# A change to a kernel

A Trainium2 kernel in Tile. Each change is traced through the code before it is run; then its result is given, and at the end why.

## The inputs

From the reference program:

~~~python
D_MODEL = 2048
BATCH = 1
SEQ = 256
DEPTH = 1
CHUNK = 64
Q_BLOCK = 128
D_PLE = 256
EPS = 1e-6
POOL_WIDTH = D_MODEL // 2
POOL_WINDOWS = (2, 4, 8, 16)
POOL_GROUPS = len(POOL_WINDOWS)
POOL_GROUP_WIDTH = POOL_WIDTH // POOL_GROUPS
V_HEAD = 128
MLA_HEADS = (D_MODEL // 2) // V_HEAD
MLA_WIDTH = MLA_HEADS * V_HEAD
QK_NOPE = 128
QK_ROPE = 64
QK_HEAD = QK_NOPE + QK_ROPE
Q_LORA = 512
KV_LORA = 512
ROPE_THETA = 10000.0
MIX_WIDTH = POOL_WIDTH + MLA_WIDTH
IN_COLS = POOL_WIDTH + Q_LORA + KV_LORA + QK_ROPE
PEER_HEADS = 8
PEER_NKEYS = 128
PEER_EXPERTS = PEER_NKEYS * PEER_NKEYS
PEER_DKEY = 256
PEER_HALF = PEER_DKEY // 2
PEER_TOPK = 16
PEER_TOK_BLOCK = 128
kernel_name = "hybrid_pool_mla_peer_ple"
_drawn_inputs = setup_inputs
def setup_inputs(seed: int = 0) -> dict:
    key = jax.random.key(seed)
    ks = jax.random.split(key, 24)
    f32 = jnp.float32
    def nrm(k, shape, scale):
        return jax.random.normal(k, shape, f32) * scale
    def gain(k, n):
        return 1.0 + 0.02 * jax.random.normal(k, (DEPTH, n), f32)
    x = jax.random.normal(ks[0], (BATCH, SEQ, D_MODEL), f32)
    p = jax.random.normal(ks[1], (DEPTH, BATCH, SEQ, D_PLE), f32)
    offs = jax.random.randint(ks[2], (BATCH, 1), 0, 4096, dtype=jnp.int32)
    positions = offs + jnp.arange(SEQ, dtype=jnp.int32)[None, :]
    return {
        "x": x,
        "p": p,
        "positions": positions,
        "mix_norm_gain": gain(ks[3], D_MODEL),
        "w_in": nrm(ks[4], (DEPTH, D_MODEL, IN_COLS), D_MODEL ** -0.5),
        "w_pool": nrm(ks[5], (DEPTH, POOL_GROUPS, POOL_GROUP_WIDTH, POOL_GROUP_WIDTH), POOL_GROUP_WIDTH ** -0.5),
        "pool_scale": 1.0 + 0.1 * jax.random.normal(ks[6], (DEPTH, POOL_WIDTH), f32),
        "q_lat_gain": gain(ks[7], Q_LORA),
        "kv_lat_gain": gain(ks[8], KV_LORA),
        "w_uq": nrm(ks[9], (DEPTH, Q_LORA, MLA_HEADS * QK_HEAD), Q_LORA ** -0.5),
        "w_ukv": nrm(ks[10], (DEPTH, KV_LORA, MLA_HEADS * (QK_NOPE + V_HEAD)), KV_LORA ** -0.5),
        "q_norm_gain": gain(ks[11], QK_HEAD),
        "k_norm_gain": gain(ks[12], QK_HEAD),
        "w_out": nrm(ks[13], (DEPTH, MIX_WIDTH, D_MODEL), MIX_WIDTH ** -0.5),
        "ffn_norm_gain": gain(ks[14], D_MODEL),
        "w_pq": nrm(ks[15], (DEPTH, D_MODEL, PEER_HEADS * PEER_DKEY), D_MODEL ** -0.5),
        "sub_k1": nrm(ks[16], (DEPTH, PEER_HEADS, PEER_NKEYS, PEER_HALF), PEER_HALF ** -0.5),
        "sub_k2": nrm(ks[17], (DEPTH, PEER_HEADS, PEER_NKEYS, PEER_HALF), PEER_HALF ** -0.5),
        "expert_u": nrm(ks[18], (DEPTH, PEER_EXPERTS, D_MODEL), D_MODEL ** -0.5),
        "expert_v": nrm(ks[19], (DEPTH, PEER_EXPERTS, D_MODEL), PEER_HEADS ** -0.5),
        "ple_norm_gain": gain(ks[20], D_MODEL),
        "w_ple_gate": nrm(ks[21], (DEPTH, D_MODEL, D_MODEL), D_MODEL ** -0.5),
        "w_ple_proj": nrm(ks[22], (DEPTH, D_PLE, D_MODEL), D_PLE ** -0.5),
    }
def setup_inputs(seed=0):
    import zlib
    import numpy as np
    out = dict(_drawn_inputs(seed))
    spreads = {}
    factors = {'mix_norm_gain': 3.13,
     'q_lat_gain': 8.0,
     'kv_lat_gain': 6.905,
     'q_norm_gain': 8.0,
     'k_norm_gain': 7.628,
     'ffn_norm_gain': 14.696,
     'ple_norm_gain': 64.0}
    for name, (base, spread) in spreads.items():
        noise = np.random.default_rng([zlib.crc32(name.encode()), seed]).standard_normal(out[name].shape)
        drawn = base * np.exp(spread * noise) if base else spread * noise
        out[name] = __import__('jax').numpy.asarray(drawn.astype(out[name].dtype))
    for name, factor in factors.items():
        out[name] = (out[name] * factor).astype(out[name].dtype)
    return out
~~~

## The kernel

This version passes the check below. Parts that the changes do not touch are left out, as marked.

~~~python
from collections import deque
import numpy as np
import concourse.bass as bass
import concourse.tile as tile
from concourse import mybir
F32 = mybir.dt.float32
F32R = mybir.dt.float32r
BF16 = mybir.dt.bfloat16
I32 = mybir.dt.int32
U32 = mybir.dt.uint32
AF = mybir.ActivationFunctionType
OP = mybir.AluOpType
AX = mybir.AxisListType
PSUM = bass.MemoryType.PSUM
DRAM = bass.MemoryType.DRAM
P = 128
T = 256
D = 2048
KT = D // P
EPS = 1e-6
NH = 8
NE = 128
# ... lines 23 to 37 stand in the diff
ROPE_THETA = 10000.0
class Feed:
    def __init__(self, nc, pool, units, loads=2, splits=2, on_pool=()):
        self.nc, self.pool, self.units = nc, pool, units
        self.loads, self.splits, self.on_pool = loads, splits, on_pool
        self.raw = {}
        self.parts = [(u, i) for u, (_, cols, parts, _) in enumerate(units) for i in range(parts)]
        self.ready = deque()
        self.n_load = self.n_split = self.n_got = 0
        self.end = len(units)
    def load(self, upto):
        while self.n_load < min(upto + 1, self.end):
            src, cols, parts, by_part = self.units[self.n_load]
            if callable(src):
                self.raw[self.n_load] = src()
                self.n_load += 1
                continue
            raw = self.pool.tile([P, 2048], F32, name="raw", tag="raw")
            w = cols // parts
            if by_part:
                for i in range(parts):
                    self.nc.scalar.dma_start(raw[:, i * w:(i + 1) * w], src[:, i * w:(i + 1) * w])
            else:
                self.nc.sync.dma_start(raw[:, :cols], src)
            self.raw[self.n_load] = raw
            self.n_load += 1
    def split(self, upto):
        while self.n_split < min(upto + 1, len(self.parts)):
            u, i = self.parts[self.n_split]
            if u >= self.end:
                break
            self.load(u)
            _, cols, parts, _ = self.units[u]
            w = cols // parts
            r = self.raw[u][:, i * w:(i + 1) * w]
            hi = self.pool.tile([P, 1024], F32R, name="hi", tag="hi")
            lo = self.pool.tile([P, 1024], F32R, name="lo", tag="lo")
            self.nc.scalar.copy(hi[:, :w], r)
            eng = self.nc.gpsimd if self.n_split in self.on_pool else self.nc.vector
            eng.tensor_tensor(lo[:, :w], r, hi[:, :w].bitcast(F32), op=OP.subtract)
            self.ready.append((hi[:, :w], lo[:, :w], w))
            self.n_split += 1
    def get(self):
        u, _ = self.parts[self.n_got]
        self.load(u + self.loads)
        self.split(self.n_got + self.splits)
        self.n_got += 1
        return self.ready.popleft()
def emit(tc, a):
    nc = tc.nc
    pe, act, dve, pool, sp = nc.tensor, nc.scalar, nc.vector, nc.gpsimd, nc.sync
    def f32(x):
        return x.bitcast(F32)
    def open_pool(**kw):
        cm = tc.tile_pool(bufs=1, **kw)
        return cm, cm.__enter__()
    def close(*cms):
        for cm in cms:
            cm.__exit__(None, None, None)
    const_cm, const = open_pool(name="const")
    strm_cm = tc.tile_pool(name="stream", bufs=3)
    strm = strm_cm.__enter__()
    ps_cm = tc.tile_pool(name="ps", bufs=8, space=PSUM)
    psp = ps_cm.__enter__()
    dram_cm, dramp = open_pool(name="dram", space=DRAM)
    coefD = dramp.tile([ROWS + 1, T], F32, name="coefD")
    flag = const.tile([1, 1], I32, name="flag")
    s2_cm, s2 = open_pool(name="s2")
    def bank():
        return psp.tile([P, 512], F32, name="bank", tag="bank")
    units = []
    def unit(src, cols=2048, parts=2, by_part=False):
        units.append((src, cols, parts, by_part))
    for g in range(4):
        unit(a["w_in_q"][g], parts=4 if g == 0 else 2, by_part=g == 0)
    for c in range(2):
        for g in range(4):
            unit(a["w_in_kv"][c, g], 1152)
    for c in range(3):
        unit(a["w_uq"][c])
# ... lines 118 to 130 left out
    order = [(1, i) for i in range(EARLY)]
    for j in range(NE):
        unit(a["U"][j])
        if START <= j < START + BETWEEN:
# ... lines 135 to 139 left out
    todo = [[0, CAPS[0] - 1], [EARLY, CAPS[1]], [0, CAPS[2]]]
    total = [n - k for k, n in todo]
    while any(k < n for k, n in todo):
        c = max(range(3), key=lambda c: (todo[c][1] - todo[c][0]) / total[c])
        order.append((c, todo[c][0]))
        todo[c][0] += 1
    order.append((0, CAPS[0] - 1))
# ... lines 147 to 151 left out
    feed_v = Feed(nc, strm, [(lambda c=c, i=i: vst["load"](c, i), D, 2, False) for c, i in order[BETWEEN:]], loads=3,
                  on_pool=ON_POOL)
    side = deque()
    def hook(n=1):
        for _ in range(n):
            if side:
                side.popleft()()
    def flush():
        while side:
            side.popleft()()
# ... lines 162 to 168 left out
    def split(hi, lo, src):
        act.copy(hi, src)
        dve.tensor_tensor(lo, src, f32(hi), op=OP.subtract)
    def evac_scaled(dst, ps, scale):
        act.activation(dst, ps, AF.Copy, scale=scale)
    def tok_mm(kts, n, lhs, psl, after=None, t_major=False):
        lh, ll = lhs
        kts = list(kts)
        i = 0
        part = 0
        while i < len(kts):
# ... lines 180 to 192 left out
            (after or hook)(*((part,) if after else ()))
# ... lines 194 to 208 left out
    h = [fr.tile([P, D], F32, name=f"h{t}") for t in range(2)]
    f1_cm, f1 = open_pool(name="front1")
    gx = f1.tile([P, 64 + T], F32, name="gx", tag="qkr", bufs=2)
    sp.dma_start(gx, a["gains_x0"])
    warm = f1.tile([P, 512], F32, name="warm", tag="junk", bufs=2)[:, 0:8]
# ... lines 214 to 219 left out
    def load_x(g):
        xr = f1.tile([P, 4, T], F32, name="xr", tag="xr", bufs=2)
# ... lines 222 to 242 left out
    def rsqrt_mean(dst, ss, n, tmp_pool):
        w = dst.shape[-1]
        v = tmp_pool.tile([P, 8], F32, name="rs_v", tag="rs_v", bufs=4)
        dve.tensor_scalar(v[:, :w], ss, 1.0 / n, EPS, op0=OP.mult, op1=OP.add)
        pool.tensor_tensor(dst, v[:, :w], nhalf[:, :w], op=OP.pow)
    zp = [f1.tile([P, 1024], F32, name=f"zp{t}", tag="zp", bufs=2) for t in range(2)]
# ... lines 249 to 252 left out
    def junk(n, dt=F32):
        return f1.tile([P, 512], F32, name="junk", tag="junk", bufs=2)[:, :n]
# ... lines 255 to 266 left out
    tok_mm(range(KT), 512, (xH, xL), psl, after=after_q)
# ... lines 268 to 279 left out
    zrow = f1.tile([P, 512], F32, name="zrow", tag="junk", bufs=2)[0:1, :T]
# ... lines 281 to 289 left out
    zl = [f1.tile([P, 1024], F32, name=f"zl{t}", tag="xr", bufs=2) for t in range(2)]
# ... lines 291 to 293 left out
    def x_norm():
        for t in range(2):
            dve.tensor_reduce(ss1[:, t:t + 1], ssx[:, t, :], axis=AX.X, op=OP.add)
        rsqrt_mean(rstd1, ss1, D, f1)
# ... lines 298 to 317 left out
    def tables(t):
# ... lines 319 to 333 left out
        sincos.append(sc)
    side.append(lambda: lat_stats(0))
    for cb in range(4):
        side.append(lambda cb=cb: lat_T(cb))
    side.append(lambda: tables(0))
    side.append(lambda: tables(1))
    for t in range(2):
        for q in (0, 2):
            side.append(lambda t=t, q=q: (x_stats(t, q), x_stats(t, q + 1)))
    side.append(x_norm)
# ... lines 344 to 357 left out
    for cb in range(4, 8):
        side.append(lambda cb=cb: lat_T(cb))
    lat_norm(0)
    side.append(lambda: (lat_stats(1), kr_stats()))
    side.append(lambda: lat_norm(1))
# ... lines 363 to 370 left out
    qrT = f1.tile([P, 4, T], F32, name="qrT", tag="xr", bufs=2)
    krT = f1.tile([P, 4, T], F32, name="krT", tag="xr", bufs=2)
# ... lines 373 to 376 left out
    qkr = [f1.tile([P, 2, NH, 64], F32, name=f"qkr{t}", tag="qkr", bufs=2) for t in range(2)]
# ... lines 378 to 411 left out
    def k_rot(t):
        kr1 = f1.tile([P, 1, 64], F32, name="krope", tag="krope", bufs=2)
# ... lines 414 to 417 left out
    for t in range(2):
        side.extend([lambda t=t: q_stats(t, 0), lambda t=t: q_stats(t, 1), lambda t=t: q_norm(t),
# ... lines 420 to 440 left out
    for t in range(2):
        side.extend([lambda t=t: k_stats(t, 0), lambda t=t: k_stats(t, 1), lambda t=t: k_norm(t),
                     lambda t=t: k_rot(t)])
    for j in range(4):
        for which in range(2):
            side.append(lambda j=j, which=which: (head_T(j, True, which), head_T(j, False, which)))
# ... lines 447 to 460 left out
    def scores(j):
        sb = []
        for i in range(2):
# ... lines 464 to 474 left out
            sb.append((o0, o1))
        pp = f1.tile([P, 768], F32, name="pp", tag="qkr", bufs=2)
        for i in range(2):
            mx = f1.tile([P, 2], F32, name="mx", tag="mx", bufs=4)
            sm = f1.tile([P, 2], F32, name="sm", tag="sm", bufs=4)
            softmax(sb[i][0], pp[:, 384 * i:384 * i + P], mx[:, 0:1], sm[:, 0:1])
            softmax(sb[i][1], pp[:, 384 * i + P:384 * (i + 1)], mx[:, 1:2], sm[:, 1:2])
        probs[j] = pp
    pTs = {}
    def probs_T(j):
        pp = probs.pop(j)
        for i in range(2):
            pt = bank()
            for b in range(3):
                pe.transpose(pt[:, b * P:(b + 1) * P], pp[:, 384 * i + b * P:384 * i + (b + 1) * P], ident)
# ... lines 490 to 492 left out
    def heads_out(j):
# ... lines 494 to 501 left out
        split(yH[:, 8 + 2 * j:10 + 2 * j, :].rearrange("p a b -> p (a b)"),
# ... lines 503 to 506 left out
    for c in range(8):
# ... lines 508 to 511 left out
        split(dH[:, c, :], dL[:, c, :], pt[:, :T])
# ... lines 513 to 529 left out
    def w_out_half(half, n, after=None):
# ... lines 531 to 535 left out
    for j in range(4):
        def after_heads(part, j=j):
            if part == 1:
                probs_T(j)
            elif part == 3:
# ... lines 541 to 547 left out
    gt_cm, gt = open_pool(name="gt", side="right")
# ... lines 549 to 561 left out
    sel_cm, sel = open_pool(name="sel", side="right")
# ... lines 563 to 570 left out
    hd = dramp.tile([2, P, D], F32, name="hd")
# ... lines 572 to 589 left out
    for n in range(4):
        w_out_half(1, n)
        if n < 3:
            side.extend([lambda n=n: h_T(n, 0), lambda n=n: h_T(n, 1), lambda n=n: h_stats(n)])
    flush()
    def h_end(step):
# ... lines 596 to 598 left out
        else:
# ... lines 600 to 603 left out
            rsqrt_mean(rstd2, ss2, D, f2)
    ones = f2.tile([P, P], F32, name="ones")
    pool.memset(ones, 1.0)
    def make_R():
        pt = bank()
        for t in range(2):
            dg = f2.tile([P, P], F32, name="dg", tag="dg", bufs=2)
# ... lines 611 to 613 left out
    def make_xn(kt):
        dve.tensor_tensor(hg[:, kt, :], hg[:, kt, :], R, op=OP.mult)
        split(xnH[:, kt, :], xnL[:, kt, :], hg[:, kt, :])
# ... lines 617 to 624 left out
    def top16(vals, idx, src, n):
        rest = sel.tile([P, 256], F32, name="rest", tag="rest", bufs=2)
# ... lines 627 to 633 left out
    def select_pairs(t, hh):
        cand = sel.tile([P, TOPK, TOPK], F32, name="cand", tag="cand", bufs=2)
# ... lines 636 to 644 left out
    def lookup(t, half, h0):
        hs = slice(h0, h0 + 4)
        eq = sel.tile([P, 4 * TOPK, TOPK], F32, name="eq", tag="eq", bufs=1)
# ... lines 648 to 654 left out
    def gates(t):
        g = sel.tile([P, NH, TOPK], F32, name="g", tag="g", bufs=2)
        sm = sel.tile([P, NH], F32, name="gsm", tag="gsm", bufs=2)
# ... lines 658 to 682 left out
    def key_scores(j):
# ... lines 684 to 689 left out
        if j % 4 == 3:
# ... lines 691 to 694 left out
            for hh in (h0, h0 + 1):
                for t in range(2):
                    side.extend([lambda t=t, hh=hh: select_keys(t, hh, 0), lambda t=t, hh=hh: select_keys(t, hh, 1),
                                 lambda t=t, hh=hh: select_pairs(t, hh)])
    for j in range(16):
        ps = bank()
        def after_pq(part, j=j):
            if j == 0:
                h_end(0)
            else:
                key_scores(j - 1)
                hook()
        feat_mm(hgH, hgL, ps, after_pq)
        qp = f2.tile([P, T], F32, name="qp", tag="qp", bufs=2)
# ... lines 709 to 712 left out
        elif j == 1:
# ... lines 714 to 716 left out
            if j >= 14:
                make_xn(j)
    st = {"tiles": 0, "groups": 0, "wk": None, "CB": None, "n_used": 0, "n_list": 0, "oh": deque(),
          "pace": 0.0, "vp": None, "asked": 0, "due": deque()}
    cms = {}
    onehots = {}
    def open_wk():
        close(sel_cm)
        cms["wk"], st["wk"] = open_pool(name="wk", side="right")
        cms["B"], pB = open_pool(name="actB", side="right")
        st["CB"] = pB.tile([P, 64, T], F32, name="CB")
    def pairs(x):
        return x.rearrange("p t (i c) -> p t i c", c=2)
    def group_hots(g):
        wk = st["wk"]
        onehots[g] = []
        sh = [P, 2, 64, 2]
        for u in range(2):
            tk = 4 * g + 2 * u
            oo = wk.tile([P, 4, 2, P], BF16, name="oo", tag="oo", bufs=3)
            m1 = wk.tile([P, 2, P], BF16, name="m1", tag="m1")
            cols = iotab.rearrange("p (i c) -> p i c", c=2)[:, None].to_broadcast(sh)
            dve.tensor_tensor(pairs(m1), cols, e1T[:, tk:tk + 2, None, :].to_broadcast(sh), op=OP.is_equal)
            dve.tensor_tensor(pairs(oo[:, 3]), cols, e2T[:, tk:tk + 2, None, :].to_broadcast(sh), op=OP.is_equal)
            for k in range(2):
                (pool if k else dve).tensor_tensor(pairs(oo[:, k]), pairs(m1),
                                                   gT[:, k, tk:tk + 2, None, :].to_broadcast(sh), op=OP.mult)
            for i in range(2):
                evac_scaled(oo[:, 2, i], m1[:, i], gT2[:, tk + i:tk + i + 1])
                onehots[g].append((oo[:, 3, i], [oo[:, k, i] for k in range(3)]))
    def group(g):
        pt = bank()
        for i, (o2, o1) in enumerate(onehots.pop(g)):
            for k in range(3):
                pe.matmul(pt[:, i * P:(i + 1) * P], o2, o1[k], start=(k == 0), stop=(k == 2))
        pv = pt.rearrange("p (t i) -> p i t", t=4)
        ts = slice(4 * g, 4 * g + 4)
        for C, base in ((CA, 0), (st["CB"], 64)):
            m = min(max(st["tiles"] - base, 0), 64)
            if m > 0:
                dve.tensor_tensor(C[:, 0:m, ts], pv[:, base:base + m, :], C[:, 0:m, ts], op=OP.mult)
            if m < 64:
                act.copy(C[:, m:64, ts], pv[:, base + m:base + 64, :])
        st["groups"] += 1
    def u_done(j, ps):
        C = CA if j < 64 else st["CB"]
        dst = C[:, j % 64, :]
        c = 4 * st["groups"]
        if c < T:
            act.activation(dst[:, c:], ps[:, c:T], AF.Gelu_apprx_tanh)
        if c > 0:
            tmp = st["wk"].tile([P, T], F32, name="gl", tag="gl")
            act.activation(tmp[:, :c], ps[:, :c], AF.Gelu_apprx_tanh)
            dve.tensor_tensor(dst[:, :c], tmp[:, :c], dst[:, :c], op=OP.mult)
        st["tiles"] += 1
    coef_rows = (coefD[1:1 + P * N0, :].rearrange("(p i) t -> p i t", i=N0),
                 coefD[1 + P * N0:, :].rearrange("(p i) t -> p i t", i=NE - N0))
    spans = deque([(8 * i, 8 * i + 8) for i in range(15)] + [(120, 124), (124, 126), (126, 127), (127, 128)])
    def write_coefs(eng):
        lo, hi = spans.popleft()
        C, b = (CA, 0) if lo < 64 else (st["CB"], 64)
        rows, r = (coef_rows[0], 0) if lo < N0 else (coef_rows[1], N0)
        eng.dma_start(rows[:, lo - r:hi - r, :], C[:, lo - b:hi - b, :])
    def kept(n, name):
        return st["wk"].tile([P, n], F32, name=name, tag="oo", bufs=3)
    def ring(shape, dt, name):
        return st["vp"].tile(shape, dt, name=name, tag="lt", bufs=3)
    def used(lo, hi, b):
        if "used" not in st:
            ut = kept(512, "used")
            st["used"] = ut[:, 0:2 * P].rearrange("p (b i) -> p b i", b=2)
            st["k1"] = ut[:, 2 * P:3 * P].bitcast(BF16).rearrange("p (k c) -> p k c", c=2)
            pool.iota(st["k1"], pattern=[[1, P], [0, 2]], base=1, channel_multiplier=0,
                      allow_small_or_imprecise_dtypes=True)
        C, o = (CA, 0) if lo < 64 else (st["CB"], 64)
        tc.keep_in_program_order(dve.tensor_reduce(
            st["used"][:, b, lo:hi], C[:, lo - o:hi - o, b * P:(b + 1) * P], axis=AX.X, op=OP.max,
            apply_absolute_value=True))
        st["n_used"] = hi
    def open_vp():
# ... lines 797 to 803 stand in the diff
        st["cb"] = ct[:, 0:3 * P].rearrange("p (c i) -> p c i", c=3)
        st["tot"] = ct[:, 3 * P:6 * P].rearrange("p (c i) -> p c i", c=3)
        st["ones"], st["tri"] = ct[:, 6 * P:7 * P], ct[:, 7 * P:8 * P]
        pool.memset(st["cb"], 0.0)
        pool.memset(st["ones"], 1.0)
        pool.memset(st["tri"], 1.0)
        pool.affine_select(out=st["tri"], in_=st["tri"], compare_op=OP.is_gt, fill=0.0, base=0,
                           pattern=[[1, P]], channel_multiplier=-1)
        lt = kept(512, "lf")
        st["lf"] = lt[:, 0:2 * NL].rearrange("p (a n) -> p a n", a=2)
        st["lohi"] = lt[:, 2 * NL:2 * NL + 2 * P].bitcast(BF16).rearrange("p (a i c) -> p a i c", a=2, c=2)
    def classes(s):
        lo, hi = STAGES[s:s + 2]
        w = hi - lo
        m = st["used"][:, :, lo:hi]
        cf = ring([P, 2, P], F32, "cf")
        st["cf"] = [cf[:, 0, :w], m[:, 0], m[:, 1]]
        st["pos"] = cf[:, 1, :w]
        dve.tensor_scalar(m, m, 0.0, None, op0=OP.is_gt)
        dve.tensor_tensor(cf[:, 0, :w], m[:, 0], m[:, 1], op=OP.mult)
        dve.tensor_tensor(m, m, cf[:, 0:1, :w].to_broadcast([P, 2, w]), op=OP.subtract)
        dve.tensor_copy(st["cb"][:, 0, lo:hi], cf[:, 0, :w])
        dve.tensor_copy(st["cb"][:, 1:3, lo:hi], m)
    def totals(s):
        tt = bank()
        for c in range(3):
            pe.matmul(tt[:, c * P:(c + 1) * P], st["cb"][:, c], st["ones"], start=True, stop=True)
        act.copy(st["tot"].rearrange("p a b -> p (a b)"), tt[:, :3 * P])
    def ranks(s):
        lo, hi = STAGES[s:s + 2]
        st["rank"] = bank()
        for c in range(3):
            r = st["rank"][:, c * P:c * P + hi - lo]
            pe.matmul(r, st["tri"], st["cb"][:, c, lo:hi], start=True, stop=False)
            pe.matmul(r, st["tot"][:, c], st["tri"][:, lo:hi], start=False, stop=True)
    def places(s):
        lo, hi = STAGES[s:s + 2]
        w = hi - lo
        pos = st["pos"]
        okt = ring([P, 2, P], F32, "ok")
        ok, tmp = okt[:, 0, :w], okt[:, 1, :w]
        for c in range(3):
# ... lines 846 to 852 stand in the diff
            if c:
                dve.tensor_tensor(pos, pos, tmp, op=OP.add)
        dve.tensor_scalar(pos, pos, -1.0, None, op0=OP.add)
    def places2(s):
        lo, hi = STAGES[s:s + 2]
        w = hi - lo
        lt = ring([P, 2, P], I32, "lhi")
        lhi = lt[:, :, :w]
        dve.tensor_copy(lhi[:, 1], st["pos"])
        dve.tensor_single_scalar(lhi[:, 0], lhi[:, 1], P - 1, op=OP.bitwise_and)
        dve.tensor_single_scalar(lhi[:, 1], lhi[:, 1], 7, op=OP.arith_shift_right)
        dve.tensor_copy(st["lohi"][:, :, :w], lhi[:, :, :, None].to_broadcast([P, 2, w, 2]))
        st["list"] = bank()
    def places3(s):
        cf = st["cf"]
        dve.tensor_tensor(cf[1], cf[1], cf[2], op=OP.add)
# ... lines 869 to 876 stand in the diff
            sh = [P, 4, n // 2, 2]
# ... lines 878 to 884 stand in the diff
        dve.tensor_tensor(pairs(oh[:, 0]), pairs(oh[:, 0]),
# ... lines 886 to 894 stand in the diff
            st["n_list"] += 1
    def list_end(s):
        into_list(s)
        out = st["list"][:, :2 * NL].rearrange("p (a n) -> p a n", a=2)
        if s == 0:
            dve.tensor_copy(st["lf"], out)
        else:
            dve.tensor_tensor(st["lf"], out, st["lf"], op=OP.add)
    def indices(i):
        v1, i2 = st["lf"][:, 0, :NT], st["lf"][:, 1, :NT]
        rows = ring([P, 2, NT], F32, "rows")
        rv, rc = rows[:, 0], rows[:, 1]
        late = ring([P, NT], F32, "late")
        dve.scalar_tensor_tensor(rv, v1, float(P), i2, op0=OP.mult, op1=OP.add)
        dve.tensor_scalar(rv, rv, -float(P), 0.0, op0=OP.add, op1=OP.max)
        dve.tensor_scalar(late, i2, float(NE - 2 * N0), float((P - 1) * N0), op0=OP.mult, op1=OP.add)
        dve.scalar_tensor_tensor(late, v1, N0 + 0.5, late, op0=OP.is_gt, op1=OP.mult)
        dve.scalar_tensor_tensor(rc, i2, float(N0), v1, op0=OP.mult, op1=OP.add)
        dve.tensor_tensor(rc, rc, late, op=OP.add)
        for c in (1, 2):
            seg = rc[:, TILE0[c]:TILE0[c] + CAPS[c]]
            dve.tensor_scalar(seg, seg, 2.0, c - 1.0, op0=OP.mult, op1=OP.add)
        dve.tensor_copy(vst["idx"][i], rows)
    def set_flag():
        dve.tensor_reduce(over[:, 3:4], over[:, 0:3], axis=AX.X, op=OP.max)
        pt = bank()
        pe.matmul(pt[0:1, 0:1], over[:, 3:4], over[:, 3:4], start=True, stop=True)
# ... lines 922 to 931 stand in the diff
        return vst["idx"][0 if c == 1 and i < EARLY else 1][:, which, n:n + 1]
    def load_v(c, i):
        if vst["n"] < BETWEEN + 3 or vst["n"] % 2:
            raw = st["vp"].tile([P, D], F32, name="vraw", tag="vraw", bufs=3)
        else:
            raw = strm.tile([P, D], F32, name="raw", tag="raw")
        vst["n"] += 1
        pool.indirect_dma_start(out=raw, out_offset=None, in_=a["V"],
                                in_offset=bass.IndirectOffsetOnAxis(ap=row(c, i, 0), axis=0))
        return raw
    vst["load"] = load_v
    half_rows = coefD.rearrange("r (b t) -> (r b) t", b=2)
    def coef_load(c, i):
        w = T if c == 0 else P
        cr = st["vp"].tile([P, T], F32, name="cr", tag="cr", bufs=4)
        src = coefD if c == 0 else half_rows
        if c == 1 and i < EARLY:
            src = src[0:2 * (1 + P * N0), :]
        pool.indirect_dma_start(out=cr[:, :w], out_offset=None, in_=src,
                                in_offset=bass.IndirectOffsetOnAxis(ap=row(c, i, 1), axis=0))
        return cr[:, :w]
    def coef_split(cr):
        w = cr.shape[-1]
        ch = st["vp"].tile([P, T], F32R, name="ccH", tag="ccH", bufs=3)
        cl = st["vp"].tile([P, T], F32R, name="ccL", tag="ccL", bufs=3)
        split(ch[:, :w], cl[:, :w], cr)
        return ch, cl
    crs, ccs, acc = deque(), deque(), [None, None]
    turns = [[j for j, (c, _) in enumerate(order) if c in (0, t + 1)] for t in range(2)]
    def first_coefs():
        while spans[0][0] < STAGES[1]:
            write_coefs(sp)
        crs.extend(coef_load(*order[n]) for n in range(3))
    def last_tile(after):
        ch, cl = ccs.popleft()
        parts = [feed_v.get() for _ in range(2)]
        for t in range(2):
            ts = slice(t * P, (t + 1) * P)
            for n in range(4):
                vh, vl, _ = parts[n // 2]
                ns = slice(512 * (n % 2), 512 * (n % 2 + 1))
                mm3(acc[t][n], ch[:, ts], cl[:, ts], vh[:, ns], vl[:, ns], start=False, stop=True)
            after(t)
    def v_tile(n, f, after=lambda i: None):
        c = order[n][0]
        if n + 3 < NT:
            crs.append(coef_load(*order[n + 3]))
        if n == 0:
            ccs.append(coef_split(crs.popleft()))
        if crs:
            ccs.append(coef_split(crs.popleft()))
        ch, cl = ccs.popleft()
        for i in range(2):
            vh, vl, _ = f.get()
            for t in ((0, 1) if c == 0 else (c - 1,)):
                if acc[t] is None:
                    acc[t] = [bank() for _ in range(4)]
                ts = slice(t * P, (t + 1) * P) if c == 0 else slice(0, P)
                for q in range(2):
                    ns = slice(512 * q, 512 * (q + 1))
                    mm3(acc[t][2 * i + q], ch[:, ts], cl[:, ts], vh[:, ns], vl[:, ns],
                        start=(n == turns[t][0]), stop=(n == turns[t][-1]))
# ... lines 994 to 1000 stand in the diff
    for j in range(NE):
        ps = bank()
        if j == 0:
            def after_u0(part):
                key_scores(15)
            feat_mm(xnH, xnL, ps, after_u0)
            close(f2_cm, f_cm)
            cms["A"], pA = open_pool(name="actA")
            CA = pA.tile([P, 64, T], F32, name="CA")
            for t in range(2):
                side.append(lambda t=t: decode(t))
                for half in range(2):
                    for h0 in (0, 4):
                        side.append(lambda t=t, half=half, h0=h0: lookup(t, half, h0))
                side.append(lambda t=t: gates(t))
                side.append(lambda t=t: slots_T(t))
            side.append(open_wk)
            side.append(lambda: group_hots(0))
            for g in range(64):
                side.append(lambda g=g: group(g))
                if g + 1 < 64:
                    side.append(lambda g=g: group_hots(g + 1))
        else:
            feat_mm(xnH, xnL, ps, u_hook)
        u_done(j, ps)
        if st["groups"] == 64:
            while st["asked"] < 120 and st["asked"] + 8 <= j + 1:
                for b in range(2):
                    side.append(lambda lo=st["asked"], b=b: used(lo, lo + 8, b))
                st["asked"] += 8
                if st["asked"] in STAGES:
                    st["due"].append(STAGES.index(st["asked"]) - 1)
            if j % 2 == 0 and spans[0][1] + 2 <= st["tiles"]:
                write_coefs(sp)
            if st["vp"] is None and spans[0][0] >= 64 and st["n_used"] >= 64:
                open_vp()
            if st["vp"] is not None and st["due"]:
                s = st["due"].popleft()
                side.extend(stage_tasks(s))
                if s == 0:
                    side.extend([lambda: indices(0), first_coefs])
        if j == NE - 2:
            side.extendleft(lambda b=b: used(120, 127, b) for b in range(2))
        u_hook()
        if START <= j < START + BETWEEN:
            v_tile(j - START, feed, lambda i: u_hook() if i else None)
    flush()
    feed.load(held - 1)
# ... lines 1049 to 1055 stand in the diff
    def proj(n, between=lambda: None):
        psl = [bank(), bank()]
        wh, wl, _ = feed.get()
        for kt in range(2):
            for t in range(2):
                ts, ns = slice(t * P, (t + 1) * P), slice(512 * kt, 512 * (kt + 1))
                mm3(psl[t], pH[:, kt, ts], pL[:, kt, ts], wh[:, ns], wl[:, ns], start=kt == 0, stop=kt == 1)
            if kt == 0:
                between()
        for t in range(2):
            yield lambda t=t: act.copy(pp[t][:, 512 * n:512 * (n + 1)], psl[t])
# ... lines 1067 to 1092 stand in the diff
        h2 = [pl.tile([P, D], F32, name=f"h2{t}") for t in range(2)]
        for t in range(2):
# ... lines 1095 to 1111 stand in the diff
            feed.load(held + 1)
    def tail(acc, pl, h2, last, filler):
        sse = pl.tile([P, 2, 4], F32, name="sse")
        ss3 = pl.tile([P, 2], F32, name="ss3")
        rstd3 = pl.tile([P, 2], F32, name="rstd3")
        gH = s2.tile([P, KT, T], F32R, name="gH", tag="yH")
        gL = s2.tile([P, KT, T], F32R, name="gL", tag="yL")
        def add_values(n, ts=range(2)):
            for t in ts:
                hs = h2[t][:, 512 * n:512 * (n + 1)]
                dve.tensor_tensor(hs, acc[t][n], hs, op=OP.add)
        def h2_stats(n):
            for t in range(2):
                jk = pl.tile([P, 512], F32, name="junk3", tag="junk3", bufs=2)
                act.activation(jk, h2[t][:, 512 * n:512 * (n + 1)], AF.Square, accum_out=sse[:, t, n:n + 1])
        def h2_T(n):
            pts = [bank(), bank()]
            for half, pt in enumerate(pts):
                for i in range(2):
                    kt = 4 * n + 2 * half + i
                    for t in range(2):
                        pe.transpose(pt[:, i * T + t * P:i * T + (t + 1) * P], h2[t][:, kt * P:(kt + 1) * P], ident)
            for i in range(2):
                for half, pt in enumerate(pts):
                    kt = 4 * n + 2 * half + i
                    split_scaled(gH[:, kt, :], gL[:, kt, :], pt[:, i * T:(i + 1) * T], g_ple[:, kt:kt + 1])
        def rstd():
            for t in range(2):
                dve.tensor_reduce(ss3[:, t:t + 1], sse[:, t, :], axis=AX.X, op=OP.add)
            rsqrt_mean(rstd3, ss3, D, pl)
        steps = [lambda: h2_T(1), lambda: (add_values(2), h2_stats(0)), lambda: h2_T(2),
                 lambda: (add_values(3), h2_stats(1)), lambda: h2_T(3), lambda: (h2_stats(2), h2_stats(3)),
                 rstd, lambda: None]
        in_order = tc.manual_schedule(engines={mybir.EngineType.PE, mybir.EngineType.DVE, mybir.EngineType.Activation})
        in_order.__enter__()
        last(add_values)
        h2_T(0)
        filler()
        for n in range(4):
            psl = [bank(), bank()]
            tok_mm(range(KT), 512, (gH, gL), psl, t_major=n == 3,
                   after=(lambda part: steps[part]()) if n == 0 else None)
            if n == 0:
                in_order.__exit__(None, None, None)
            for t in range(2):
                for q in range(2 if n == 3 else 1):
                    w = 256 if n == 3 else 512
                    o = pl.tile([P, 512], F32, name="o", tag="o", bufs=4)[:, :w]
                    cs = slice(512 * n + w * q, 512 * n + w * (q + 1))
                    act.activation(o, psl[t][:, w * q:w * (q + 1)], AF.Sigmoid, scale=rstd3[:, t:t + 1])
                    dve.tensor_tensor(o, o, pp[t][:, cs], op=OP.mult)
                    dve.tensor_tensor(o, o, h2[t][:, cs], op=OP.add)
                    (sp if n == 3 and t == 1 and q == 1 else act).dma_start(a["out"][t * P:(t + 1) * P, cs], o)
    def last_adds(add_values):
        def after(t):
            if t == 0:
                feed.split(feed.n_got)
            for n in range(2):
                add_values(n, [t])
            if t == 1:
                feed.split(feed.n_got + 1)
        last_tile(after)
    tail(acc, pl, h2, last_adds, lambda: proj_all(3))
    close(e_cm)
    def all_values():
        fb_cm, fb = open_pool(name="fb", side="right")
        zero = fb.tile([P, 512], F32R, name="zero")
        wide = fb.tile([P, 512], F32, name="wide")
        pool.memset(wide, 0.0)
        act.copy(zero, wide)
        acc = [[bank() for _ in range(4)] for _ in range(2)]
        for t in range(2):
            for n in range(4):
                pe.matmul(acc[t][n], zero[:, :P], zero, start=True, stop=False)
        Vt = a["V"].rearrange("(i p) d -> i p d", p=P)
        for rows, i0 in ((coef_rows[0], 0), (coef_rows[1], N0)):
            with tc.For_i(0, rows.shape[1], 1) as j:
                raw = fb.tile([P, D], F32, name="fraw")
                sp.dma_start(raw, Vt[bass.ds(j + i0, 1)].rearrange("i p d -> p (i d)"))
                cr = fb.tile([P, T], F32, name="fcr")
                sp.dma_start(cr, rows[:, bass.ds(j, 1), :].rearrange("p i t -> p (i t)"))
                vh = fb.tile([P, D], F32R, name="fvh")
                vl = fb.tile([P, D], F32R, name="fvl")
                split(vh, vl, raw)
                ch = fb.tile([P, T], F32R, name="fch")
                cl = fb.tile([P, T], F32R, name="fcl")
                split(ch, cl, cr)
# ... lines 1199 to 1208 left out
    with tc.If(n_over > 0):
# ... lines 1210 to 1212 left out
        for n in range(4):
            for g in range(4):
                again.append((a["w_gate"][n, g], 2048, 2, False))
# ... lines 1216 to 1221 left out
    close(cms["V"], cms["wk"], gt_cm, s2_cm, dram_cm, ps_cm, strm_cm, const_cm)
# ... lines 1223 to 1229 left out
    return np.ascontiguousarray(m.reshape(4, 2, P, T).transpose(2, 1, 0, 3), dtype=np.float32)
# ... lines 1231 to 1269 left out
def kernel(**inputs):
# ... lines 1271 to 1277 left out
    aps["out"] = nc.dram_tensor("out_h", (T, D), F32, kind="ExternalOutput").ap()
    with tile.TileContext(nc, schedule_with_timeline_sim=True) as tc:
        with tc.manual_schedule(engines={mybir.EngineType.SP}):
            emit(tc, aps)
    r = _run(nc, [{f"in_{k}": v for k, v in arrays.items()}], core_ids=[0])
    return r.results[0]["out_h"].reshape(1, T, D)
~~~

## The check

Each version is built for the chip and then run in the instruction-level simulator with its race detector on. The run must end, and the outputs must be finite and agree with the reference within bounds. A version can fail by a data race, a semaphore race, a deadlock, NaN or inf, wrong values, a read of memory that it has not written, or a refusal by the build. The simulator fills memory that was never written with NaN and refuses most reads of bytes that still belong to an earlier tile. Tile gives a tile its slot at its first write; tiles of one tag take their slots in the order in which the code first writes them, while other ready work may be reordered; a deadlock over slots is found when the kernel is built.

## Change 1, to the kernel above

~~~diff
--- before.py
+++ after.py
@@ -23,15 +23,16 @@
 TOPK = 16
 NEG = -3.0e38
 MASK = -1.0e30
-CAPS = (33, 32, 32)
+CAPS = (32, 32, 32)
 TILE0 = (0, CAPS[0], CAPS[0] + CAPS[1])
 NT = sum(CAPS)
 ROWS = NE * P
 STAGES = (0, 96, 120, 128)
 N0 = STAGES[1]
-EARLY = 17
+EARLY = 21
 BETWEEN = 11
 START = 116
+H2 = 21
 ON_POOL = (1, 2)
 NL = NT + NT % 2
 WINDOWS = (2, 4, 8, 16)
@@ -797,7 +798,8 @@
         close(cms["A"])
         cms["V"], vp = open_pool(name="vp")
         st["vp"] = vp
-        st["pr"] = vp.tile([P, 2 * T], F32, name="pr")
+        st["pp"] = [vp.tile([P, D], F32, name=f"pp{t}") for t in range(2)]
+        st["pr"] = st["pp"][1][:, :2 * T]
         sp.dma_start(st["pr"], a["pT"])
         vst["idx"] = [vp.tile([P, 2, NT], I32, name=f"idx{i}") for i in range(2)]
         ct = kept(512, "ct").bitcast(BF16)
@@ -846,7 +848,7 @@
             r = st["rank"][:, c * P:c * P + w]
             cf = st["cf"][c]
             dve.scalar_tensor_tensor(ok, r, CAPS[c] * P - 0.5, cf, op0=OP.is_lt, op1=OP.mult)
-            if c == 1 and s == len(STAGES) - 2:
+            if c == 1 and s > 0:
                 dve.scalar_tensor_tensor(ok, r, EARLY * P - 0.5, ok, op0=OP.is_gt, op1=OP.mult)
             dve.tensor_tensor(cf, cf, ok, op=OP.subtract)
             dve.scalar_tensor_tensor(tmp if c else pos, r, TILE0[c] * P + 1.0, ok, op0=OP.add, op1=OP.mult)
@@ -869,8 +871,7 @@
         dve.tensor_tensor(cf[1], cf[1], cf[0], op=OP.add)
         dve.tensor_reduce(over[:, s:s + 1], cf[1], axis=AX.X, op=OP.max)
     def columns(s, k):
-        if s < 2:
-            into_list(s)
+        into_list(s, 1)
         j = k - STAGES[s]
         lohi = st["lohi"]
         def among(a, n):
@@ -878,7 +879,7 @@
             return (iotab[:, :n].rearrange("p (i c) -> p i c", c=2)[:, None].to_broadcast(sh),
                     a[:, :, None, :].to_broadcast(sh))
         ol = ring([P, 4, P], BF16, "ol")
-        oh = st["vp"].tile([P, 2, 4, NL], BF16, name="oh", tag="oh", bufs=2)
+        oh = st["vp"].tile([P, 2, 4, NL], BF16, name="oh", tag="oh", bufs=3)
         dve.tensor_tensor(pairs(ol), *among(lohi[:, 0, j:j + 4], P), op=OP.is_equal)
         dve.tensor_tensor(pairs(oh[:, 0]), *among(lohi[:, 1, j:j + 4], NL), op=OP.is_equal)
         dve.tensor_scalar(oh[:, 1], oh[:, 0], i2col, None, op0=OP.mult)
@@ -886,9 +887,9 @@
                           st["k1"][:, k:k + 4, None, :].to_broadcast([P, 4, NL // 2, 2]), op=OP.mult)
         for i in range(4):
             st["oh"].append((ol[:, i], oh[:, :, i]))
-    def into_list(s):
+    def into_list(s, keep=0):
         out = st["list"][:, :2 * NL].rearrange("p (a n) -> p a n", a=2)
-        while st["oh"]:
+        while len(st["oh"]) > 4 * keep:
             ol, oh = st["oh"].popleft()
             k = st["n_list"]
             pe.matmul(out, ol, oh, start=(k == STAGES[s]), stop=(k == STAGES[s + 1] - 1))
@@ -922,10 +923,10 @@
         dve.tensor_copy(flag, pt[0:1, 0:1])
     def stage_tasks(s):
         lo, hi = STAGES[s:s + 2]
-        out = [lambda f=f: f(s) for f in (classes, totals, ranks, places, places2, places3)]
+        out = [lambda f=f: f and f(s) for f in (classes, None, totals, None, ranks, None, places, places2, places3)]
         for k in range(lo, hi, 4):
             out.append(lambda k=k: columns(s, k))
-        out.append(lambda: list_end(s))
+        out += [lambda: None, lambda: list_end(s)]
         return out
     def row(c, i, which):
         n = TILE0[c] + i
@@ -994,7 +995,7 @@
             after(i)
     CA = None
     def u_hook(*_):
-        st["pace"] += 1.75 if st["wk"] and st["groups"] < 64 else 1.0
+        st["pace"] += 1.75 if st["wk"] and st["groups"] < 64 else 1.25
         while st["pace"] >= 1.0:
             hook()
             st["pace"] -= 1.0
@@ -1049,7 +1050,7 @@
     while spans:
         write_coefs(sp)
     vp = st["vp"]
-    pp = [vp.tile([P, D], F32, name=f"pp{t}") for t in range(2)]
+    pp = st["pp"]
     pH = vp.tile([P, 2, T], F32R, name="pH")
     pL = vp.tile([P, 2, T], F32R, name="pL")
     split(pH.rearrange("p a b -> p (a b)"), pL.rearrange("p a b -> p (a b)"), st["pr"])
@@ -1067,26 +1068,14 @@
     def proj_all(n):
         for f in proj(n):
             f()
-    s = len(STAGES) - 2
     feed_v.load(2)
-    in_order = tc.manual_schedule(engines={mybir.EngineType.PE, mybir.EngineType.DVE, mybir.EngineType.Activation})
-    in_order.__enter__()
-    proj_all(0)
     for b in range(2):
         used(127, 128, b)
-    classes(s)
-    out = list(proj(1, lambda: totals(s)))
-    feed_v.split(0)
-    for f in out:
-        f()
-    out = list(proj(2, lambda: ranks(s)))
-    places(s)
-    places2(s)
-    feed_v.split(1)
-    columns(s, 120)
-    columns(s, 124)
-    for f in out:
-        f()
+    for n in range(3):
+        proj_all(n)
+        feed_v.split(n)
+    side.extend(stage_tasks(2))
+    side.append(lambda: indices(1))
     close(cms["B"])
     e_cm, pl = open_pool(name="ple", side="right")
     def load_h2(pl):
@@ -1095,17 +1084,10 @@
             sp.dma_start(h2[t], hd[t])
         return h2
     for j in range(BETWEEN, NT - 1):
-        v_tile(j, feed_v)
-        if j == BETWEEN:
-            list_end(s)
-            indices(1)
-        elif j == EARLY + 8:
-            places3(s)
-        elif j == NT // 2:
+        v_tile(j, feed_v, lambda i: hook())
+        if j == NT // 2:
             set_flag()
-        if j == EARLY:
-            in_order.__exit__(None, None, None)
-        if j == EARLY + 4:
+        if j == H2:
             h2 = load_h2(pl)
         elif j == NT - 6:
             feed.end = len(units)
~~~

### Trace

1. The diff, in order.
- Constants: `CAPS[0]` 33 to 32, so NT 97 to 96 and NL 98 to 96; EARLY 17 to 21; new `H2 = 21`.
- `open_vp`: `pp0`, `pp1` are created here, and `pr` becomes `pp1[:, :512]`.
- `places`: the class-1 cut applies for every s > 0.
- `columns` / `into_list`: one column group of four stays queued; tag "oh" gets 3 slots.
- `stage_tasks`: empty tasks are put between the steps.
- `u_hook`: pace 1.25.
- After the U loop: manual order is removed, `feed_v.split(n)` follows each projection, stage 2 goes through `side`, and v tiles call `hook()`.
- `load_h2` runs at j == 21.

2. Constants. The order is 21 early entries, then 31 of class 0, 32 − 21 = 11 of class 1, 32 of class 2, and a last (0, 31): 21 + 31 + 11 + 32 + 1 = 96 = NT. The loop `range(BETWEEN, NT - 1)` covers 11 to 94, and `last_tile` takes entry 95, a class-0 one as its two-tile use of `ch[:, ts]` needs. In `lf`, 2·96 + 256 = 448 of 512 columns are used. The list output is 192 fp32 columns, within one 2 KiB bank.

3. Does the smaller class 0 lose experts? Where `ok` is 0, `cf` keeps a one, `places3` reduces it into `over[:, s]`, and `set_flag` feeds the branch `with tc.If(n_over > 0)`. An overflow goes to `all_values`, which walks every expert. The inside of the branch is partly left out; the counting that leads to it is intact.

4. Early rows. `row` gives idx[0] for class 1 with i < 21, and idx[0] is written after stage 0 only. A stage-1 expert with class-1 rank below 2688 would be in lf but not in idx[0]. The new `s > 0` cut clears its `ok`, so it counts as an overflow rather than vanishing. Unfilled places have v1 = 0, so `rv` is clamped to 0 and `rc` is 0, giving coefficient row 0 (row 1 of the half-row view for class 2); coefD has that extra row ahead of the experts' rows, and its fill is in left-out lines. This part agrees with EARLY.

5. `pr` inside `pp1`. The DMA writes `pp1[:, :512]`, and that is the tile's first write. `split(pH, pL, st["pr"])` reads exactly those columns. `proj(0)` later writes `pp[1][:, 0:512]` from PSUM, after matmuls that need pH and pL, and through the same tile, so the write-after-read is tracked. The other columns are written by proj 1 to 3 before the tail reads them. No stale read appears.

6. Space in vp, bytes per partition: idx 1536, pp 16384, oh 3·1536 = 4608, lt 3·1024 = 3072, vraw 24576, cr 4096, ccH and ccL 6144, pH and pL 4096. The sum is 64512. Before, idx was 1600 (padded), oh 3136 and pr 2048 more, giving 65152. The pool shrinks.

7. The list pipeline. Columns call 1: queue 0, pushes 4. Call 2: 4 is not above 4, pushes to 8. Call 3: pops 4, pushes to 8. Each later call does the same. So two `oh` tiles wait while a third slot is still being read: three slots suffice. `ol` shares tag "lt" with three slots: cf, ok, lhi, then ol1. Is cf still needed? `places3` is its last user and precedes columns. ol4 takes ol1's place, and ol1's matmuls were written in call 3. `list_end` drains with keep 0, so stage 0 has k = 0..95, stage 1 96..119, stage 2 120..127, each with one start and one stop. The flag that clears a bank, which the Trainium skill's PSUM page describes as acting on a whole bank by quadrant, is set only on the first matmul of this group, alone in its bank.

8. Is `first_coefs` written before v_tile(0) at j = 116? Stage 0 has 9 + 24 + 2 = 35 tasks, plus two. Before it had 6 + 24 + 1 + 2 = 33 at pace 1.0. Now 37 / 1.25 = 29.6 hook calls, fewer than before, so it cannot slip later on that count. Stage 1 has 17 tasks, and `flush()` finishes any rest. `None` tasks give `f and f(s)`, which evaluates to None harmlessly.

9. Stage 2 against its consumers. After `flush()` the queue is empty, then 9 + 2 + 2 = 13 tasks and `indices(1)` make 14. `v_tile` calls `after(i)` twice per tile, so j = 11..17 runs all 14, `indices(1)` at the second call of j = 17. The first reader of idx[1] is entry 21: `coef_load(*order[n + 3])` at j = 18, and `feed_v.get()` at j = 18, loading unit 7 + 3 = 10, which is order[21]. At j = 17 both reach only entry 20, still early. So the write precedes every read in program order, by one tile's margin, and dependency tracking then holds the gathers.

10. PSUM banks. `acc[0]` holds 4 from the early tiles. The projection takes 2 and is done before. Stage 2 takes totals, rank and list: 7 of 8 at most. Entry 21 is (0, 0) by the tie in `max`, so `acc[1]` opens at j = 21, after `list_end` at j = 17. Does removing manual order allow a cycle? First writes of the tag keep code order, and list and rank depend on nothing from `acc[1]`; their slots come free. `set_flag` at j = 48 asks for a ninth bank while eight are held; PE is not in manual order there, so its matmul can be put off until `add_values` frees an accumulator, and nothing in the accumulation reads the flag.

11. Stream slots "hi" and "lo", 3 each. proj 0's get may split ahead by two. Each `feed_v.split(n)` follows the matmuls of proj n, so it reuses a slot whose readers are already written. At v_tile(11) parts 0 to 2 are ready; the second get splits part 3 after part 0's matmuls. The exact end of `feed` lies in left-out lines. No slot is asked for ahead of its release.

12. Removed order. `used(127, 128, b)` still precedes stage 2's `classes`, reads CB before `close(cms["B"])`, and no stage-2 task reads CB. `over[:, 2]` is written by j = 15, well before 48. `load_h2` at 21 equals the old 17 + 4.

13. Weighing: the riskiest new access is the idx[1] read at j = 18, closed by `side.append(lambda: indices(1))` executing as the fourteenth hook at j = 17. The remaining doubt is the left-out stream bounds and the scheduler's freedom. The forecast is that the version passes.

Verdict before the run: it passes the check (chance of passing: 83 in 100).

### Result

The version passed the check. It also gave the right result on a Trainium2 chip.

## Why change 1 passed

A near version read memory that it had not written, or went out of bounds:

~~~text
RuntimeError: Attempt to read data for sbuf tensor idx1_10704 (id: 1289) accessed memory that's potentially conflicting with
  - CA_3820 (line 1010, 
~~~

From that version to this one:

~~~diff
--- before.py
+++ after.py
@@ -30,5 +30,5 @@
 STAGES = (0, 96, 120, 128)
 N0 = STAGES[1]
-EARLY = 17
+EARLY = 21
 BETWEEN = 11
 START = 116
~~~

The narrowest place is the first read of `idx[1]`. `row` uses it for every entry after the first `EARLY`, and `v_tile` gathers three tiles ahead: `crs.append(coef_load(*order[n + 3]))`, with `load_v` also reaching entry j + 3.

The change removes `indices(1)` from directly after tile 11. It is now the last of 14 queued tasks: 9 steps, 2 `columns` calls, 2 closing tasks and itself. `lambda i: hook()` runs two per tile, so `indices(1)` runs at the end of j = 17. With `EARLY = 21`, `order[21]` is (0, 0), first gathered at j = 18.

The near version keeps this queue but has `EARLY = 17`. There `order[17]` is (0, 0), gathered at j = 14 after only six tasks. Its message reports a read of `idx1` in bytes conflicting with `CA`, the tile of the pool that `open_vp` closes with `close(cms["A"])`. The cut message names no reader; `coef_load` or `load_v` at j = 14 is likely. In the kernel before the change, `EARLY = 17` was protected by `indices(1)` at `j == BETWEEN`.

The deciding rule comes from the code's call order and the check: a tile must be written before it is read. Tile's dependency tracking cannot wait for a write issued later.

The trace in hindsight. Step 9 decided it: 14 tasks, two per tile, against the first `idx[1]` read at j = 18. Its "by one tile's margin" is false: no tile lies between the second hook of j = 17 and `coef_load` at the start of j = 18. With `EARLY = 20` that read would come at j = 17 before its hooks (not run), so 21 is the smallest value that fits.

Step 8 compares hook calls with the kernel before the change, which passed, so it needs no count of how often `feat_mm`, which is left out, calls `u_hook`. Steps 4 and 11 name left-out lines. Step 10 leans on the scheduler deferring the flag's matmul. The pass settles, for this build, the bank and stream-slot doubts; the right chip result is separate support. It does not show that the overflow branch ran.

To carry over. When a change moves an index table's write from a fixed tile into a hook queue, count the tasks and hooks per tile, and compare the tile of that write with the first gather that reads the table, including its prefetch distance.
